# Expert stage: the first four keys' gates kept in SBUF, activations prefetched earlier, four fewer parked tiles

A Trainium2 kernel in raw Bass, reviewed for correctness before it was run.

## The reference

~~~python
import jax
import jax.numpy as jnp
from jax import lax
import numpy as np
D_MODEL = 1024
BATCH = 1
SEQ = 512
DEPTH = 1
CHUNK = 64
N_META = 16
Q_BLOCK = 128
A_HEADS = 8
A_HEAD_DIM = 64
A_KV_RANK = 128
IDX_HEADS = 8
IDX_DIM = 64
TOPK_MAX = 256
B_HEADS = 8
B_HEAD_DIM = 64
DECAY_LORA = 64
AAA_LORA = 64
GATE_LORA = 128
B_LNX_EPS = 64e-5
PEER_HEADS = 8
PEER_NKEYS = 128
PEER_QDIM = 256
PEER_HALF = PEER_QDIM // 2
PEER_TOPK = 16
PEER_EXPERTS = PEER_NKEYS * PEER_NKEYS
A_WIDTH = A_HEADS * A_HEAD_DIM
B_WIDTH = B_HEADS * B_HEAD_DIM
N_BRANCH = 2
A_SIZES = (A_WIDTH, A_KV_RANK, IDX_HEADS * IDX_DIM, IDX_DIM, IDX_HEADS)
B_SIZES = (B_WIDTH, B_WIDTH, B_WIDTH, DECAY_LORA, AAA_LORA, GATE_LORA)
B_COLS = sum(B_SIZES)
GATE_COLS = N_BRANCH * D_MODEL
IN_SIZES = A_SIZES + (B_COLS, GATE_COLS)
N_IN = sum(IN_SIZES)
LN_EPS = 1e-5
kernel_name = "hybrid_dsa_rwkv7_peer_block"
def _split(t, sizes):
    idx = np.cumsum(np.array(sizes))[:-1]
    return jnp.split(t, [int(i) for i in idx], axis=-1)
def _layernorm(x, g, b, eps=LN_EPS):
    xf = x.astype(jnp.float32)
    mu = jnp.mean(xf, axis=-1, keepdims=True)
    var = jnp.mean(jnp.square(xf - mu), axis=-1, keepdims=True)
    return ((xf - mu) * lax.rsqrt(var + eps) * g + b).astype(x.dtype)
def _rmsnorm(x, g, eps=1e-6):
    xf = x.astype(jnp.float32)
    return (xf * lax.rsqrt(jnp.mean(xf * xf, axis=-1, keepdims=True) + eps) * g).astype(x.dtype)
def _chunk_ids(n):
    t = jnp.arange(n, dtype=jnp.int32)
    return jnp.where(t < N_META, 0, 1 + (t - N_META) // CHUNK)
def _token_shift(p, mu):
    prev = jnp.pad(p, ((0, 0), (1, 0), (0, 0)))[:, :-1]
    return p + (prev - p) * mu
def _dsa_mixer(q, c_kv, q_idx, k_idx, w_idx, kv_norm_g, w_uk, w_uv, kidx_g, kidx_b, k_sel):
    Bn, T = q.shape[0], q.shape[1]
    c_kv = _rmsnorm(c_kv, kv_norm_g)
    k_idx = _layernorm(k_idx, kidx_g, kidx_b)
    q_abs = jnp.einsum('bthd,rhd->bthr', q, w_uk)
    cid = _chunk_ids(T)
    nblk = T // Q_BLOCK
    w_scale = (IDX_HEADS ** -0.5) * (IDX_DIM ** -0.5)
    att_scale = A_HEAD_DIM ** -0.5
    def blocks(a):
        return jnp.moveaxis(a.reshape((Bn, nblk, Q_BLOCK) + a.shape[2:]), 1, 0)
    def one_block(args):
        qa, qi, wi, qc = args
        logits = jnp.einsum('bqhd,bsd->bqhs', qi, k_idx).astype(jnp.float32)
        score = jnp.einsum('bqh,bqhs->bqs', wi.astype(jnp.float32) * w_scale, jax.nn.relu(logits))
        admissible = cid[None, :] <= qc[:, None]
        score = jnp.where(admissible[None], score, -jnp.inf)
        top_s, top_i = lax.top_k(score, k_sel)
        valid = jnp.isfinite(top_s)
        c_sel = jax.vmap(lambda c, i: c[i])(c_kv, top_i)
        s = jnp.einsum('bqhr,bqkr->bqhk', qa, c_sel).astype(jnp.float32) * att_scale
        s = jnp.where(valid[:, :, None, :], s, -jnp.inf)
        p = jax.nn.softmax(s, axis=-1).astype(c_sel.dtype)
        o_lat = jnp.einsum('bqhk,bqkr->bqhr', p, c_sel)
        return jnp.einsum('bqhr,rhd->bqhd', o_lat, w_uv)
    out = lax.map(one_block, (blocks(q_abs), blocks(q_idx), blocks(w_idx), cid.reshape(nblk, Q_BLOCK)))
    return jnp.moveaxis(out, 0, 1).reshape(Bn, T, A_WIDTH)
def _rwkv7_mixer(r, k, v, wl, al, gl, w0, w2, a0, a2, g2, k_k, k_a, r_k, lnx_g, lnx_b):
    Bn, T = r.shape[0], r.shape[1]
    H, N = B_HEADS, B_HEAD_DIM
    f32 = jnp.float32
    w_log = -jax.nn.softplus(-(w0 + jnp.tanh(wl) @ w2).astype(f32)) - 0.5
    decay = jnp.exp(-jnp.exp(w_log))
    a = jax.nn.sigmoid((a0 + al @ a2).astype(f32))
    g = jax.nn.sigmoid(gl) @ g2
    heads = lambda t: t.reshape(Bn, T, H, N).astype(f32)
    kk = heads(k * k_k)
    kk = kk * lax.rsqrt(jnp.sum(kk * kk, axis=-1, keepdims=True) + 1e-12)
    k = k * (1.0 + (a - 1.0) * k_a)
    rh, kh, vh, ah, dh = heads(r), heads(k), heads(v), heads(a), heads(decay)
    bh = kk * ah
    def step(S, inp):
        r_t, w_t, k_t, v_t, kk_t, b_t = inp
        sa = jnp.einsum('bhvk,bhk->bhv', S, -kk_t)
        S = S * w_t[:, :, None, :] + sa[..., None] * b_t[:, :, None, :] + v_t[..., None] * k_t[:, :, None, :]
        return S, jnp.einsum('bhvk,bhk->bhv', S, r_t)
    tm = lambda t: jnp.moveaxis(t, 1, 0)
    S0 = jnp.zeros((Bn, H, N, N), f32)
    _, y = lax.scan(step, S0, (tm(rh), tm(dh), tm(kh), tm(vh), tm(kk), tm(bh)))
    y = jnp.moveaxis(y, 0, 1)
    mu = jnp.mean(y, axis=-1, keepdims=True)
    var = jnp.mean(jnp.square(y - mu), axis=-1, keepdims=True)
    y = ((y - mu) * lax.rsqrt(var + B_LNX_EPS)).reshape(Bn, T, B_WIDTH) * lnx_g + lnx_b
    bonus = jnp.sum(rh * kh * r_k.reshape(H, N).astype(f32), axis=-1, keepdims=True) * vh
    y = (y + bonus.reshape(Bn, T, B_WIDTH)) * g
    return y.astype(r.dtype)
def _peer(x, wq, subkeys, u, v):
    Bn, T, D = x.shape
    n = Bn * T
    xf = x.reshape(n, D)
    q = (xf @ wq).reshape(n, PEER_HEADS, 2, PEER_HALF)
    s = jnp.einsum('nhpd,hpkd->nhpk', q, subkeys).astype(jnp.float32)
    s_top, i_top = lax.top_k(s, PEER_TOPK)
    cand = s_top[:, :, 0, :, None] + s_top[:, :, 1, None, :]
    cand_idx = i_top[:, :, 0, :, None] * PEER_NKEYS + i_top[:, :, 1, None, :]
    best_s, best_j = lax.top_k(cand.reshape(n, PEER_HEADS, -1), PEER_TOPK)
    expert = jnp.take_along_axis(cand_idx.reshape(n, PEER_HEADS, -1), best_j, axis=-1)
    gate = jax.nn.softmax(best_s, axis=-1)
    nblk = n // Q_BLOCK
    def one_block(args):
        xb, eb, gb = args
        h = jnp.einsum('nd,nhkd->nhk', xb, u[eb]).astype(jnp.float32)
        coef = (gb * jax.nn.gelu(h, approximate=False)).astype(xb.dtype)
        return jnp.einsum('nhk,nhkd->nd', coef, v[eb])
    out = lax.map(one_block, (xf.reshape(nblk, Q_BLOCK, D),
                              expert.reshape(nblk, Q_BLOCK, PEER_HEADS, PEER_TOPK),
                              gate.reshape(nblk, Q_BLOCK, PEER_HEADS, PEER_TOPK)))
    return out.reshape(Bn, T, D)
def setup_inputs(seed: int = 0) -> dict:
    key = jax.random.key(seed)
    ks = iter(jax.random.split(key, 40))
    f32 = jnp.float32
    L, D = DEPTH, D_MODEL
    beta = (8.0 * DEPTH) ** -0.25
    nrm = lambda shape, scale: jax.random.normal(next(ks), shape, f32) * scale
    uni = lambda shape: jax.random.uniform(next(ks), shape, f32)
    return {
        "x": nrm((BATCH, SEQ, D), 1.0),
        "meta": nrm((N_META, D), 1.0),
        "ln_in_g": 1.0 + nrm((D,), 0.02),
        "ln_in_b": nrm((D,), 0.02),
        "w_in": nrm((L, D, N_IN), D ** -0.5),
        "b_gate": nrm((L, GATE_COLS), 0.02),
        "a_kv_norm_g": 1.0 + nrm((L, A_KV_RANK), 0.02),
        "a_w_uk": nrm((L, A_KV_RANK, A_HEADS, A_HEAD_DIM), A_KV_RANK ** -0.5),
        "a_w_uv": nrm((L, A_KV_RANK, A_HEADS, A_HEAD_DIM), A_KV_RANK ** -0.5),
        "a_kidx_g": 1.0 + nrm((L, IDX_DIM), 0.02),
        "a_kidx_b": nrm((L, IDX_DIM), 0.02),
        "b_mu": uni((L, B_COLS)),
        "b_w0": -6.0 + 5.0 * uni((L, B_WIDTH)),
        "b_w2": nrm((L, DECAY_LORA, B_WIDTH), 0.1),
        "b_a0": nrm((L, B_WIDTH), 0.1),
        "b_a2": nrm((L, AAA_LORA, B_WIDTH), 0.1),
        "b_g2": nrm((L, GATE_LORA, B_WIDTH), GATE_LORA ** -0.5),
        "b_k_k": 0.85 + nrm((L, B_WIDTH), 0.02),
        "b_k_a": 1.0 + nrm((L, B_WIDTH), 0.02),
        "b_r_k": nrm((L, B_WIDTH), 0.1),
        "b_lnx_g": 1.0 + nrm((L, B_WIDTH), 0.02),
        "b_lnx_b": nrm((L, B_WIDTH), 0.02),
        "w_pa": nrm((L, A_WIDTH, D), beta * A_WIDTH ** -0.5),
        "w_pb": nrm((L, B_WIDTH, D), beta * B_WIDTH ** -0.5),
        "w_o": nrm((L, D, D), beta * D ** -0.5),
        "ln1_g": 1.0 + nrm((L, D), 0.02),
        "ln1_b": nrm((L, D), 0.02),
        "peer_wq": nrm((L, D, PEER_HEADS * PEER_QDIM), D ** -0.5),
        "peer_subkeys": nrm((L, PEER_HEADS, 2, PEER_NKEYS, PEER_HALF), PEER_HALF ** -0.5),
        "peer_u": nrm((L, PEER_EXPERTS, D), D ** -0.5),
        "peer_v": nrm((L, PEER_EXPERTS, D), beta),
        "ln2_g": 1.0 + nrm((L, D), 0.02),
        "ln2_b": nrm((L, D), 0.02),
    }
def reference(x, meta, ln_in_g, ln_in_b, w_in, b_gate, a_kv_norm_g, a_w_uk, a_w_uv, a_kidx_g, a_kidx_b,
              b_mu, b_w0, b_w2, b_a0, b_a2, b_g2, b_k_k, b_k_a, b_r_k, b_lnx_g, b_lnx_b,
              w_pa, w_pb, w_o, ln1_g, ln1_b, peer_wq, peer_subkeys, peer_u, peer_v, ln2_g, ln2_b):
    Bn, S, D = x.shape
    T = N_META + S
    T_pad = -(-T // Q_BLOCK) * Q_BLOCK
    k_sel = min(TOPK_MAX, S // 4)
    alpha = (2.0 * DEPTH) ** 0.25
    h = jnp.concatenate([jnp.broadcast_to(meta[None].astype(x.dtype), (Bn, N_META, D)), x,
                         jnp.zeros((Bn, T_pad - T, D), x.dtype)], axis=1)
    h = _layernorm(h, ln_in_g, ln_in_b)
    for l in range(DEPTH):
        p = h @ w_in[l]
        aq, ackv, aqi, aki, awi, bcols, gcols = _split(p, IN_SIZES)
        bcols = _token_shift(bcols, b_mu[l])
        br, bk, bv, bwl, bal, bgl = _split(bcols, B_SIZES)
        o_a = _dsa_mixer(aq.reshape(Bn, T_pad, A_HEADS, A_HEAD_DIM), ackv,
                         aqi.reshape(Bn, T_pad, IDX_HEADS, IDX_DIM), aki, awi,
                         a_kv_norm_g[l], a_w_uk[l], a_w_uv[l], a_kidx_g[l], a_kidx_b[l], k_sel)
        o_b = _rwkv7_mixer(br, bk, bv, bwl, bal, bgl, b_w0[l], b_w2[l], b_a0[l], b_a2[l], b_g2[l],
                           b_k_k[l], b_k_a[l], b_r_k[l], b_lnx_g[l], b_lnx_b[l])
        gates = jax.nn.sigmoid((gcols + b_gate[l]).astype(jnp.float32)).astype(h.dtype)
        mixed = gates[..., :D] * (o_a @ w_pa[l]) + gates[..., D:] * (o_b @ w_pb[l])
        h = _layernorm(alpha * h + mixed @ w_o[l], ln1_g[l], ln1_b[l])
        h = _layernorm(alpha * h + _peer(h, peer_wq[l], peer_subkeys[l], peer_u[l], peer_v[l]),
                       ln2_g[l], ln2_b[l])
    return h[:, N_META:T]
_drawn_inputs = setup_inputs
def setup_inputs(seed=0):
    import zlib
    import numpy as np
    out = dict(_drawn_inputs(seed))
    spreads = {}
    factors = {'b_gate': 7.603,
     'a_kv_norm_g': 6.764,
     'a_kidx_g': 4.771,
     'a_kidx_b': 5.097,
     'b_w2': 3.286,
     'b_a0': 3.575,
     'b_k_k': 5.366,
     'b_k_a': 4.524,
     'b_lnx_g': 4.699,
     'b_lnx_b': 4.804,
     'ln2_g': 2.907,
     'ln2_b': 2.743}
    for name, (base, spread) in spreads.items():
        noise = np.random.default_rng([zlib.crc32(name.encode()), seed]).standard_normal(out[name].shape)
        drawn = base * np.exp(spread * noise) if base else spread * noise
        out[name] = jnp.asarray(drawn.astype(out[name].dtype))
    for name, factor in factors.items():
        out[name] = (out[name] * factor).astype(out[name].dtype)
    return out
~~~

## The kernel before

This version passed the check below.

Parts that the change does not touch are left out, as marked.

~~~python
from contextlib import ExitStack
import numpy as np
import concourse.bass as bass
from concourse import mybir
F32 = mybir.dt.float32
BF16 = mybir.dt.bfloat16
F32R = mybir.dt.float32r
U32 = mybir.dt.uint32
ALU = mybir.AluOpType
ACT = mybir.ActivationFunctionType
AX = mybir.AxisListType
P = 128
D = 1024
KD = D // P
META, SEQ, CHUNK = 16, 512, 64
T = META + SEQ
NT = SEQ // P
HALF = T // 2
LN_EPS, RMS_EPS, KK_EPS, LNX_EPS = EPSILONS = 1e-5, 1e-6, 1e-12, 64e-5
ALPHA = 2.0 ** 0.25
HEADS, HD = 8, 64
PAIRS = HEADS * HD // P
KV = 128
TOPK = min(256, SEQ // 4)
ISCALE = HEADS ** -0.5 * HD ** -0.5
ASCALE = HD ** -0.5
EXPERT_KEYS, PEER_HEADS, PEER_TOPK = 128, 8, 16
LOT = 16
PICKS = PEER_HEADS * PEER_TOPK
DENSE = SEQ - P
LOTS = DENSE // LOT
BETWEEN = 16
PARKED = 4 * PEER_HEADS + BETWEEN + 2 * LOTS + 6
GATHER_RING = 8
MARK, FILL, LOW = -3.4e38, -3.3e38, -1.0e30
CT_QI, CT_KI, CT_CKV = 0, 4, 5
CT_R, CT_K, CT_V, CT_WA, CT_G = 6, 10, 14, 18, 19
CT_Q, CT_GATE = 20, 24
NCT = 40
PARTS = ((0, 0), (0, 1), (1, 0))
PW = T + 1
PARAMS = [("ln_in_g", 8), ("ln_in_b", 8), ("mu", 14), ("b_gate", 16), ("kv_g", 1), ("ki_g", 1), ("ki_b", 1),
          ("w0", 4), ("a0", 4), ("k_k", 4), ("k_a", 4), ("r_k", 4), ("lnx_g", 4), ("lnx_b", 4),
          ("ln1_g", 8), ("ln1_b", 8)]
PCOL, _n = {}, 0
for _name, _w in PARAMS:
    PCOL[_name] = _n
    _n += _w
NPARAM = _n
MASK_BELOW16, MASK_BELOW32, MASK_BELOW64, MASK_ABOVE16, MASK_ABOVE64, MASK_UPTO64, MASK_EYE = range(7)
TILES = [(0, META)] + [(META + P * i, P) for i in range(NT)]
WIDTH = [META + P * (i + 1) for i in range(NT)]
# ... lines 53 to 64 left out
def semaphores(nc, ctx, stage):
    made = []
    def sem(name):
        made.append(nc.alloc_semaphore(f"{stage}.{name}"))
# ... lines 69 to 74 left out
def build(nc, a, out):
    with ExitStack() as ctx:
        def sb(name, shape, dt=F32, at=None):
            return (at or ctx).enter_context(nc.sbuf_tensor(name, shape, dt))
        def semaphore(name, at=None):
            return (at or ctx).enter_context(nc.semaphore(name))
        ps = ctx.enter_context(nc.psum_tensor("ps", [P, 8, 512], F32))
# ... lines 82 to 91 left out
        dense = nc.dram_tensor("dense_gates", [LOTS, P, P * LOT], F32, kind="Internal").ap()
        gates_dram = nc.dram_tensor("branch_gates", [2 * KD, P, SEQ], F32, kind="Internal").ap()
        parked = nc.dram_tensor("parked_gelu", [PARKED, P, DENSE], F32, kind="Internal").ap()
# ... lines 95 to 119 left out
def project(nc, a, g):
# ... lines 121 to 124 left out
    PAIRS_ALL = NCT // 2
    KEPT = CT_GATE // 2
    INDEX = CT_R // 2
    OPERANDS = (CT_G + 1) // 2
    LOGITS_AFTER = (INDEX + 1, INDEX + 2, INDEX + 3, INDEX + 5)
    with ExitStack() as ctx:
        sb = lambda name, shape, dt=F32: ctx.enter_context(nc.sbuf_tensor(name, shape, dt))
# ... lines 132 to 162 left out
        TWO_BANKS = sum(HEADS for w in WIDTH if w <= 512)
# ... lines 164 to 235 left out
        def _(dve):
# ... lines 237 to 243 left out
            def moments(i):
# ... lines 245 to 248 left out
                settle()
                v_.bn_aggr(mv[0:n, i, :], stats[0:n, i, :, :]).then_inc(var_ready, 1)
            def normed(i):
                n = TILES[i][1]
# ... lines 253 to 407 left out
        def _(act):
            def high(s, j, landings, free=True):
                act.wait_ge(w_landed[j], landings * 16)
                if free:
                    act.wait_ge(tile_done, s - 1)
                nc.scalar.activation(w_hl[:, j, 0, :], w_staged[:, j, :], ACT.Copy).then_inc(w_high, 1)
            act.sem_inc(tile_read, 2)
            act.wait_ge(eps_made, len(EPSILONS))
# ... lines 416 to 421 left out
            def high_h(i):
                t0, n = TILES[i]
                act.wait_ge(hT_whole_v, i + 1)
                act.wait_ge(hT_whole_s, i + 1)
                nc.scalar.activation(hT_hl[:, 0, :, t0:t0 + n], whole[i % 2][:, :, 0:n], ACT.Copy).then_inc(hT_high, 1)
            def whole_h(i):
                n = TILES[i][1]
# ... lines 429 to 445 left out
            act.wait_ge(wiw_landed, 16)
            nc.scalar.activation(wi_hl[:, 0], wi_w[:, :, :], ACT.Copy).then_inc(wi_high, 1)
            whole_h(2)
            high_h(2)
# ... lines 450 to 463 left out
            def query_pair(i):
                for j in range(2):
                    high(i * 2 + (j + 2), j, i + 2)
                    act.wait_ge(tile_done, i * 2 + (j + 1))
                    nc.scalar.activation(p_all[:, i * 2 + j, 1 + META:PW], ps[:, 4 + 2 * j, :], ACT.Copy).then_inc(tile_read, 1)
            def gate_pair(i, with_next=True):
                for j in range(2):
# ... lines 471 to 481 left out
            def lows(first, last):
                for n in range(first, last):
# ... lines 484 to 489 left out
                    else:
                        nc.scalar.activation(in_halves(out_gate[:, c, :]), low_banks(n), ACT.Copy).then_inc(low_read, 1)
            def root_of(n, bank, scale, e):
                act.wait_ge(summed, (3, 2)[n])
# ... lines 494 to 504 left out
            act.wait_ge(wi_summed, 1)
            nc.scalar.activation(wi_by_head, ps[0:HEADS, 0, :], ACT.Copy).then_inc(wi_taken, 1)
            query_pair(1)
            pair(INDEX - 1)
# ... lines 509 to 686 left out
def attend(nc, a, g):
    ps, ident, p_all, attended, barred = g["ps"], g["ident"], g["p_all"], g["attended"], g["barred"]
    with ExitStack() as ctx:
        sb = lambda name, shape: ctx.enter_context(nc.sbuf_tensor(name, shape, F32))
# ... lines 691 to 756 left out
        def _(act):
            act.wait_ge(c_turned, 1)
            nc.scalar.activation(c_tok[:, 1:1 + NT, :], ps[:, 6, :].rearrange("p (b r) -> p b r", b=NT), ACT.Copy
                                 ).then_inc(c_copied, 1)
            nc.scalar.activation(c_tok[0:META, 0, :], ps[0:META, 7, 0:KV], ACT.Copy).then_inc(c_copied, 1)
            for h in range(HEADS):
                act.wait_ge(abs_done, h + 1)
                nc.scalar.activation(q_abs[:, h, :], ps[:, h % 4, :], ACT.Copy).then_inc(abs_copied, 1)
            def softmax(i, heads):
                for h in heads:
# ... lines 767 to 774 left out
            def take_lat(i, half):
# ... lines 776 to 778 left out
                nc.scalar.activation(lat[:, 4 * half:4 * half + 4, :], ps[:, 6, :].rearrange("p (h q) -> p h q", h=4),
                                     ACT.Copy).then_inc(lat_copied, 1)
            def take_out(i):
                act.wait_ge(out_done, i + 1)
                nc.scalar.activation(attended[:, :, P * i:P * (i + 1)], ps[:, 7, :].rearrange("p (j q) -> p j q", j=4),
                                     ACT.Copy).then_inc(out_copied, 1)
            softmax(0, range(HEADS))
            for i in range(NT):
                for u in range(units(i)):
# ... lines 788 to 790 left out
                    if n >= 3:
                        act.wait_ge(used, n - 2)
                    nc.scalar.activation(probT[0:m, n % 3, :], ps[0:m, 4 + n % 2, :], ACT.Copy).then_inc(turn_copied, 1)
                    if u:
                        softmax(i + 1, heads_at(i, u - 1))
# ... lines 796 to 891 left out
def scan_chunks(nc, a, g):
    ps = g["ps"]
    p_all, chunk_decay, masks = g["p_all"], g["chunk_decay"], g["masks"]
    with ExitStack() as ctx:
        sb = lambda name, shape: ctx.enter_context(nc.sbuf_tensor(name, shape, F32))
# ... lines 897 to 920 left out
        GRAMS = [(aT, bT, lambda d: [(low16, MASK_BELOW16), (low32, MASK_BELOW32), (low64, MASK_BELOW64)]),
# ... lines 922 to 925 left out
        NG = len(GRAMS)
        INV, EYE = "inv", "eye"
        STEPS = [(up16, low16, pw[0], "s", "copy", 0, 0),
# ... lines 929 to 942 left out
        THROUGH, X, U, S, Y = 3, 3, 5, 6, 7
# ... lines 944 to 1035 left out
        def _(act):
# ... lines 1037 to 1040 left out
            def take_y(tt):
                t0, n = TILES[tt]
                act.wait_ge(y_parts, 3 * tt + 1)
                nc.scalar.activation(aT[:, :, t0:t0 + n], ps[:, Y, :].rearrange("p (j t) -> p j t", j=PAIRS)[:, :, 0:n],
                                     ACT.Copy).then_inc(y_read, 1)
            for tt, (t0, n) in enumerate(TILES):
                w = min(n, CHUNK)
                past = chunks_of(tt - 1) if tt else []
                for i, (dst, bank) in enumerate(((v_tok, 0), (k_tok, 1), (b_tok, 2))):
                    act.wait_ge(turned, 3 * tt + i + 1)
                    nc.scalar.activation(dst[0:n, tt % 2, :], ps[0:n, bank, :], ACT.Copy).then_inc(tok_copied, 1)
                for i, (_, _, dst, engine, _, _, _) in enumerate(steps_of(tt)):
                    if engine == "s":
# ... lines 1054 to 1253 left out
def join(nc, a, g):
# ... lines 1255 to 1257 left out
    with ExitStack() as ctx:
        sb = lambda name, shape: ctx.enter_context(nc.sbuf_tensor(name, shape, F32))
# ... lines 1260 to 1288 left out
        def _(act):
# ... lines 1290 to 1292 left out
            def root_of(i):
                act.wait_ge(var_ready, i + 1)
                nc.scalar.activation(std[:, i:i + 1], mv[:, i, 1:2], ACT.Sqrt, bias=eps[:, 0:1]).then_inc(std_ready, 1)
            root_of(0)
            for i in range(NT):
# ... lines 1298 to 1352 left out
        def _(dve):
# ... lines 1354 to 1361 left out
            def take_branch(n):
                if n % KD == 0:
                    dve.wait_ge(gates_landed[n // KD], 16)
                dve.wait_ge(branch_done, n + 1)
                v_.tensor_tensor(gate(n), ps[:, 4 + n % 4, :], gate(n), ALU.mult).then_inc(branch_read, 1)
            take_branch(0)
            take_branch(1)
# ... lines 1369 to 1383 left out
            def mix(c):
                dve.wait_ge(branch_read, KD + c + 1)
                v_.tensor_tensor(gate(c), gate(c), gate(KD + c), ALU.add).then_inc(mixed_ready, 1)
            for c in range(KD):
                take_branch(KD + c)
# ... lines 1389 to 1397 left out
            for i in range(NT):
# ... lines 1399 to 1406 left out
                settle()
                v_.bn_aggr(mv[:, i, :], stats[:, i, :, :]).then_inc(var_ready, 1)
                dve.wait_ge(std_ready, i + 1)
                put(v_.reciprocal(rstd[:, i:i + 1], std[:, i:i + 1]))
# ... lines 1411 to 1437 left out
def peer(nc, a, g, out):
    ps, ident, h1T, h_hl, dense, parked = g["ps"], g["ident"], g["h1T"], g["h_hl"], g["dense"], g["parked"]
    h_tok, gathering, eps = g["h_tok"], g["gathering"], g["eps"]
    NP = PEER_HEADS * PEER_TOPK
    K = PEER_TOPK
    PER_HEAD = 6
    QUERIES = 2 * PEER_HEADS
    TOPK_TILES = PEER_HEADS * PER_HEAD
    FIRST_LOT = TOPK_TILES + BETWEEN
    TILES_A_LOT = 2
    FIRST_BEHIND = FIRST_LOT + LOTS * TILES_A_LOT
    GATES_AT = BETWEEN - 4
    FOUR = 4
    FOURS = LOTS * LOT // FOUR
    PARTS3 = 3
    RING = 4
    BY_POOL = FIRST_LOT
    DEEP = 2 * RING
    LOOP, COEFS, HLS = 8, 4, 3
    TILES_D = DENSE // P
    FRESH = EXPERT_KEYS - PARKED
    LEAD = 2
    V_AT, U_AT, s = {}, {}, QUERIES + PARKED
    for k in range(EXPERT_KEYS):
        if k + LEAD < EXPERT_KEYS and k + LEAD >= PARKED:
            U_AT[k + LEAD] = s
            s += 1
        V_AT[k] = s
        s += 1
    STREAMED = s
    BEHIND = PARKED - (4 * PEER_HEADS + BETWEEN + 2 * LOTS)
    DOTS_A_LOT, DOTS_BEHIND = 2, 3
    used_behind = [DOTS_A_LOT * LOTS + DOTS_BEHIND * (n + 1) for n in range(BEHIND)]
    EARLY = used_behind[-1]
    A_PARKED = 1.1
    BEFORE_FRESH = EARLY + int(A_PARKED * PARKED)
    used_by = [EARLY + int(A_PARKED * (k + 1)) if k < PARKED else
               min(2 * PICKS, BEFORE_FRESH + -(-(2 * PICKS - BEFORE_FRESH) * (k + 1 - PARKED) // (FRESH - HLS)))
               for k in range(EXPERT_KEYS)]
    DOTTED = next(k for k in range(EXPERT_KEYS) if used_by[k] >= PICKS)
    used_by[DOTTED] = PICKS
    def expert_of(s):
        return s // PER_HEAD * (PER_HEAD - 2) + (s % PER_HEAD - 2) if s < TOPK_TILES else s - QUERIES
    def place_of(s):
        return s % RING if s < QUERIES + PARKED else (s - QUERIES - PARKED + RING) % DEEP
    def before_in_place(s):
        return s - DEEP if s >= QUERIES + PARKED + DEEP else max(
            n for n in range(QUERIES + PARKED) if n < s and n % RING == place_of(s))
    landings = {}
    for s in range(STREAMED):
        landings[s] = 1 + sum(place_of(n) == place_of(s) for n in range(s))
    def freed_by(s):
        s -= RING
        if s < QUERIES + PARKED:
            return "tile", s + 2
        for k in V_AT:
            if V_AT[k] == s:
                return "sum", k + 1
            if U_AT.get(k) == s:
                return "tile", QUERIES + k + 2
    def source(s):
        for at, table in ((V_AT, a["v"]), (U_AT, None)):
            for k, n in at.items():
                if n == s:
                    return a["stream"][QUERIES + k] if table is None else table[k]
    with ExitStack() as ctx:
        sb = lambda name, shape, dt=F32, at=ctx: at.enter_context(nc.sbuf_tensor(name, shape, dt))
        sem = semaphores(nc, ctx, "peer")
        staged = sb("w_staged", [P, RING, KD * P])
        w_hl = sb("w_hl", [P, RING, 2, KD * P], F32R)
        free = h1T.rearrange("p k t -> p (k t)")
        act_out = free[:, 2048:3072].rearrange("p (j t) -> p j t", j=2)
        qT = free[:, 3072:4096].rearrange("p (j t) -> p j t", j=2)
        stage = [staged[:, j, :] for j in range(RING)] + [free[:, 1024 * j:1024 * (j + 1)] for j in (1, 3, 0, 2)]
        top = sb("top", [P, 2, NT, K])
        top_at = sb("top_at", [P, 2, NT, K], U32)
        keys = sb("keys", [P, 2, NT, K])
        best = sb("best6", [P, NT, K])
        best_at = sb("best_at", [P, NT, K], U32)
        split_at = sb("split_at", [P, 2, NT, K], U32)
        place = sb("place", [P, 2, NT, K])
        picks = sb("picks", [P, 3, NT, NP])
        gateT = sb("gateT", [P, DENSE])
        gate_parts = sb("gate_parts", [P, FOURS, PARTS3, FOUR], BF16)
        picks_b = sb("picks_b", [P, 2, DENSE], BF16)
        small = sb("small", [P, NT * PEER_HEADS])
        count16, count128 = sb("count16", [P, K]), sb("count128", [P, P, 2], BF16)
        with ExitStack() as first:
            sub_keys = sb("sub_keys", [P, 2 * PEER_HEADS, P], at=first)
            s_head = sb("s_head", [P, 2, 2, NT, P], at=first)
            cand = sb("cand", [P, NT, K * K], at=first)
            is_place = sb("is_place", [P, 2, NT, K, K], at=first)
        with ExitStack() as second:
            lot = sb("lot", [P, 2, P, LOT], at=second)
            hot1 = sb("hot1", [P, RING, PARTS3, 2, P, 2], BF16, at=second)
            hot2 = sb("hot2", [P, RING, 2, P, 2], BF16, at=second)
            is_key = sb("is_key", [P, 2, 2, P, 2], BF16, at=second)
        with ExitStack() as third:
            gates = sb("gates", [P, 2, LOTS, LOOP * LOT], at=third)
            coef_hl = sb("coef_hl", [P, HLS, 2, DENSE], F32R, at=third)
            coefs = sb("coef", [P, COEFS, DENSE], at=third)
            coef = [coefs[:, j, :] for j in range(COEFS)]
            stats, mv, std, rstd = (sb("stats2", [P, NT, 2, 6], at=third), sb("mv2", [P, NT, 2], at=third),
                                    sb("std2", [P, NT], at=third), sb("rstd2", [P, NT], at=third))
        g_row, b_row = g["rows_g"][:, 0, :], g["rows_g"][:, 1, :]
        g2_row, b2_row = staged[:, 0, :], staged[:, 1, :]
        rows_landed, rows_order = sem("rows_landed"), sem("rows_order")
        landed = [sem(f"w_landed{j}") for j in range(DEEP)]
        h_high, h_low = sem("h_high"), sem("h_low")
        w_high, w_low, late_low = sem("w_high"), sem("w_low"), sem("late_low")
        tile_done, gelu_made = sem("tile_done"), sem("gelu_made")
        act_parked = [sem(f"act_parked{j}") for j in range(2)]
        keys_landed, counted = sem("sub_keys_landed"), sem("counted")
        q_copied, s_done, s_copied, topped = (sem(n) for n in ("q_copied", "s_done", "s_copied", "topped"))
        order_sem, softmax_sem = sem("dve_order6"), sem("softmax_order")
        lowered, raised, gates_ready, picks_turned, picks_copied = (
            sem(n) for n in ("lowered", "raised", "gates_ready", "picks_turned", "picks_copied"))
        gate_split, compared = sem("gate_split"), sem("compared")
        hot_ready, four_done, four_copied = sem("hot_ready"), sem("four_done"), sem("four_copied")
        lot_stored = [sem(f"lot_stored{j}") for j in range(2)]
        act_landed = [sem(f"act_landed{j}") for j in range(COEFS)]
        gates_landed = [sem(f"gates_landed{j}") for j in range(2)]
        coef_high, coef_low, weighed, sum_done = sem("coef_high"), sem("coef_low"), sem("weighed"), sem("sum_done")
        ln_order, var_ready, std_ready, row_landed, ready = (
            sem(n) for n in ("dve_order7", "var2", "std2_ready", "row2_landed", "out_ready"))
        few_gelu, few_weighed = sem("few_gelu"), sem("few_weighed")
        stored = sem("out_stored")
        block = ctx.enter_context(nc.Block())
        tile_bank = lambda n, is_query: n % 2 if is_query else 2 + n % 2
        @block.sync
        def _(sp):
            def load(s, j):
                sp.dma_start(staged[:, j % RING, :], a["stream"][s]).then_inc(landed[j % RING], 16)
            def load_late(s):
                j = place_of(s)
                if j < RING:
                    sp.wait_ge(late_low, before_in_place(s) - BY_POOL + 1)
                elif s >= QUERIES + PARKED + DEEP:
                    sp.wait_ge(late_low, s - DEEP - BY_POOL + 1)
                sp.dma_start(stage[j], source(s) if s >= QUERIES + PARKED else a["stream"][s]).then_inc(landed[j], 16)
            def load_from(first, end):
                for s in range(first, min(end, STREAMED)):
                    load_late(s)
            def load_gates(i):
                if i >= 2:
                    sp.wait_ge(weighed, LOOP * (i - 1))
                sp.dma_start(gates[:, i % 2], dense[:, :, LOOP * LOT * i:LOOP * LOT * (i + 1)].rearrange("l p k -> p l k")
                             ).then_inc(gates_landed[i % 2], 16)
            def load_parked(k):
                if k >= COEFS:
                    sp.wait_ge(coef_low, k - COEFS + 1)
                sp.wait_ge(act_parked[k % 2], 16 * (k // 2 + 2))
                sp.dma_start(coef[k % COEFS], parked[k]).then_inc(act_landed[k % COEFS], 16)
            for j in range(RING):
                load(j, j)
            sp.dma_start(g_row, a["ln1_g"].partition_broadcast(P)).then_inc(rows_landed, 16)
            sp.dma_start(b_row, a["ln1_b"].partition_broadcast(P)).then_inc(rows_landed, 16)
            sp.dma_start(sub_keys[:, :, :], a["sub_keys"]).then_inc(keys_landed, 16)
            with sp.Fori(0, BY_POOL // 8) as i:
                for j in range(8):
                    sp.wait_ge(w_low, i * 8 + (j + 1))
                    load(i * 8 + (j + RING), j)
            for n in range(LOTS):
                if n == LOTS - 2:
                    load_from(QUERIES + PARKED, QUERIES + PARKED + 3)
                first = FIRST_LOT + TILES_A_LOT * n + RING
                load_from(first, min(first + TILES_A_LOT, QUERIES + PARKED))
                sp.wait_ge(four_copied, 4 * (n + 1))
                sp.dma_start(dense[n], lot[:, n % 2, :, :].rearrange("p k n -> p (k n)")).then_inc(lot_stored[n % 2], 16)
            load_from(FIRST_BEHIND + RING, QUERIES + PARKED)
            for j in range(2):
                sp.wait_ge(lot_stored[j], 16 * (LOTS // 2))
            load_gates(0)
            for k in range(COEFS):
                load_parked(k)
            for j in range(2):
                sp.wait_ge(act_parked[j], 16 * (PARKED // 2 + 1))
            load_from(QUERIES + PARKED + 3, QUERIES + PARKED + DEEP)
            for k in range(EXPERT_KEYS):
                if k + LEAD in U_AT:
                    load_from(U_AT[k + LEAD] + DEEP, U_AT[k + LEAD] + DEEP + 1)
                load_from(V_AT[k] + DEEP, V_AT[k] + DEEP + 1)
                if k == 1:
                    load_gates(1)
                if k % LOOP == LOOP - 3 and LOOP < k < EXPERT_KEYS - LOOP:
                    load_gates(k // LOOP + 1)
                if k + COEFS < PARKED:
                    load_parked(k + COEFS)
            sp.wait_ge(late_low, STREAMED - BY_POOL)
            sp.dma_start(g2_row, a["ln2_g"].partition_broadcast(P)).then_inc(row_landed, 16)
            sp.dma_start(b2_row, a["ln2_b"].partition_broadcast(P)).then_inc(row_landed, 16)
            for t in range(NT):
                sp.wait_ge(ready, t + 1)
                sp.dma_start(out[0, P * t:P * (t + 1), :], h_tok[:, t, :]).then_inc(stored, 16)
            sp.wait_ge(stored, 16 * NT)
        @block.gpsimd
        def _(pool):
            nc.gpsimd.iota(count16[:, :], [[1, K]], 0, 0, allow_small_or_imprecise_dtypes=True).then_inc(counted, 1)
            nc.gpsimd.iota(count128[:, :, :], [[1, P], [0, 2]], 0, 0, allow_small_or_imprecise_dtypes=True).then_inc(counted, 1)
            def low(s, j):
                pool.wait_ge(w_high, s + 1)
                nc.gpsimd.tensor_tensor(w_hl[:, j % RING, 1, :], staged[:, j % RING, :],
                                        w_hl[:, j % RING, 0, :].bitcast(F32), ALU.subtract).then_inc(w_low, 1)
            with pool.Fori(0, BY_POOL // 8) as i:
                for j in range(8):
# ... lines 1643 to 1647 left out
        def _(act):
# ... lines 1649 to 1653 left out
            def high(s, j, landings, free=True):
                act.wait_ge(landed[j % RING], landings * 16)
                if free:
                    act.wait_ge(tile_done, s - 2)
                nc.scalar.activation(w_hl[:, j % RING, 0, :], staged[:, j % RING, :], ACT.Copy).then_inc(w_high, 1)
            def gelu(s, n, m, turn, bank):
                act.wait_ge(tile_done, s + 2)
# ... lines 1661 to 1664 left out
            for k in range(KD):
                nc.scalar.activation(h_hl[:, 0, k, :], h1T[:, k, :], ACT.Copy).then_inc(h_high, 1)
                if k == 3:
                    high(0, 0, 1, free=False)
# ... lines 1669 to 1671 left out
            with act.Fori(0, PEER_HEADS // 2) as i:
                for j in range(2 * PER_HEAD):
                    r, m = j // PER_HEAD, j % PER_HEAD
                    high(i * (2 * PER_HEAD) + (j + 3), j + 3, i * 3 + ((j + 3) // RING + 1))
                    if m < 2:
                        act.wait_ge(tile_done, i * (2 * PER_HEAD) + (j + 2))
                        nc.scalar.activation(qT[:, m, :], ps[:, tile_bank(m, True), :], ACT.Copy).then_inc(q_copied, 1)
                        continue
                    n = 4 * r + m - 2
                    gelu(i * (2 * PER_HEAD) + j, i * 8 + n, n, i * 4 + (n // 2 + 1), tile_bank(n, False))
                    if m == 3:
                        act.wait_ge(topped, i * 2 + (r + 1))
                        for x in range(2):
                            act.wait_ge(s_done, i * 4 + (2 * r + x + 1))
                            nc.scalar.activation(s_head[:, r, x], ps[:, 4 + 2 * r + x, :].rearrange("p (t k) -> p t k", t=NT),
                                                 ACT.Copy).then_inc(s_copied, 1)
            def high_of(s):
                if s < STREAMED:
                    what, n = freed_by(s)
                    act.wait_ge(landed[place_of(s)], 16 * landings[s])
                    act.wait_ge(tile_done if what == "tile" else sum_done, n)
                    nc.scalar.activation(w_hl[:, s % RING, 0, :], stage[place_of(s)], ACT.Copy).then_inc(w_high, 1)
            def expert(s, behind=False):
                high_of(s + 3)
                n = expert_of(s)
                gelu(s, n, n, n // 2 + 1, n % 2 if behind else tile_bank(n, False))
            for j in range(BETWEEN):
                expert(TOPK_TILES + j)
                if j == GATES_AT - 3:
                    act.wait_ge(lowered, 1)
                    nc.scalar.activation(picks[:, 2], picks[:, 2], ACT.Exp).then_inc(raised, 1)
            def copy(n, q):
                act.wait_ge(four_done, 4 * n + q + 1)
                nc.scalar.activation(lot[:, n % 2, :, FOUR * q:FOUR * (q + 1)].rearrange("p k n -> p n k"),
                                     ps[:, 4 + q, :].rearrange("p (n k) -> p n k", n=FOUR), ACT.Copy
                                     ).then_inc(four_copied, 1)
            for n in range(LOTS):
                if n >= 2:
                    act.wait_ge(lot_stored[n % 2], 16 * (n // 2))
                s = FIRST_LOT + TILES_A_LOT * n
                expert(s)
                copy(n, 0)
                copy(n, 1)
                expert(s + 1)
                copy(n, 2)
                copy(n, 3)
            for s in range(FIRST_BEHIND, QUERIES + PARKED):
                expert(s, behind=True)
            def high_coef(k):
                act.wait_ge(weighed, k + 1)
                if k >= HLS:
                    act.wait_ge(sum_done, k - HLS + 1)
                nc.scalar.activation(coef_hl[:, k % HLS, 0, :], coef[k % COEFS], ACT.Copy).then_inc(coef_high, 1)
            for k in range(EXPERT_KEYS):
                if k >= PARKED:
                    act.wait_ge(tile_done, QUERIES + k + 2)
                    act.wait_ge(coef_low, k - COEFS + 1)
                    nc.scalar.activation(coef[k % COEFS], ps[:, k % 2, 0:DENSE], ACT.Gelu).then_inc(gelu_made, 1)
                high_coef(k)
                if k + LEAD in U_AT:
                    high_of(U_AT[k + LEAD] + 3)
                high_of(V_AT[k] + 3)
                if k == DOTTED:
                    act.wait_ge(gathering["used"], PICKS)
                    nc.scalar.activation(gathering["hidden"][:, :], gathering["hidden"][:, :], ACT.Gelu).then_inc(few_gelu, 1)
            for t in range(NT):
                act.wait_ge(var_ready, t + 1)
                nc.scalar.activation(std[:, t:t + 1], mv[:, t, 1:2], ACT.Sqrt, bias=eps[:, 0:1]).then_inc(std_ready, 1)
        @block.tensor
        def _(pe):
            pe.sem_inc(tile_done, 1)
            def tile(s, j, bank, width, low, before, first=False):
# ... lines 1744 to 1747 left out
                for k in range(KD):
                    if first:
                        pe.wait_ge(h_low, k + 1)
                    for part in range(2):
                        nc.tensor.matmul(ps[:, bank, 0:width], w_hl[:, j % RING, 0, P * k:P * (k + 1)],
                                         h_hl[:, part, k, lo:SEQ], start=(k == 0 and part == 0), stop=False)
                pe.wait_ge(*low)
# ... lines 1755 to 1782 left out
            for j in range(BETWEEN):
                if j == GATES_AT:
                    pe.wait_ge(s_copied, QUERIES + 4)
                    pe.wait_ge(gates_ready, 1)
                    for x in range(3):
# ... lines 1788 to 1792 left out
            def four(u):
                q = u % 4
                if u >= 4:
                    pe.wait_ge(four_copied, u - 3)
                pe.wait_ge(hot_ready, u + 1)
                for n in range(FOUR):
# ... lines 1799 to 1812 left out
            def sums(k, tiles=range(TILES_D)):
# ... lines 1814 to 1816 left out
                if k == 0:
                    pe.wait_ge(four_copied, FOURS)
                    pe.wait_ge(gelu_made, PARKED - BEHIND + 2)
                for t in tiles:
                    for n, (c, v) in enumerate(((0, 0), (0, 1), (1, 0))):
# ... lines 1822 to 1835 left out
        def _(dve):
# ... lines 1837 to 1907 left out
            v_.scalar_tensor_tensor(gathering["index"][:, :], picks[:, 0, 0, :], float(EXPERT_KEYS), picks[:, 1, 0, :],
                                    ALU.mult, ALU.add).then_inc(gathering["picked"], 1)
            v_.tensor_copy(small[:, :], gate[:, :, 0]).then_inc(softmax_sem, 1)
            dve.wait_ge(softmax_sem, 1)
            wide = small[:, :].unsqueeze(2).broadcast_to([P, NT * PEER_HEADS, K])
            v_.tensor_tensor(gate, gate, wide, ALU.subtract).then_inc(lowered, 1)
            dve.wait_ge(raised, 1)
            v_.tensor_reduce(small[:, :], gate, AX.X, ALU.add).then_inc(softmax_sem, 1)
            dve.wait_ge(softmax_sem, 2)
            v_.reciprocal(small[:, :], small[:, :]).then_inc(softmax_sem, 1)
            dve.wait_ge(softmax_sem, 3)
            v_.tensor_tensor(gate, gate, wide, ALU.mult).then_inc(gates_ready, 1)
            dve.wait_ge(gates_ready, 1)
            v_.tensor_copy(gathering["gate"][:, :], picks[:, 2, 0, :]).then_inc(softmax_sem, 1)
            for x in range(3):
                dve.wait_ge(picks_turned, x + 1)
# ... lines 1924 to 1932 left out
            def four(u):
                r, now = u % RING, slice(FOUR * u, FOUR * (u + 1))
                count = count128[:, :, :].unsqueeze(1).broadcast_to([P, 2, P, 2])
                pairs = lambda x: picks_b[:, x, now].rearrange("p (m n) -> p m n", n=2).unsqueeze(2).broadcast_to([P, 2, P, 2])
                if u >= RING:
                    dve.wait_ge(four_done, u - RING + 1)
                v_.tensor_tensor(is_key[:, u % 2], count, pairs(0), ALU.is_equal).then_inc(compared, 1)
                v_.tensor_tensor(hot2[:, r], count, pairs(1), ALU.is_equal)
# ... lines 1941 to 1946 left out
            def low(s):
                if s < STREAMED:
                    dve.wait_ge(w_high, s + 1)
                    v_.tensor_tensor(w_hl[:, s % RING, 1, :], stage[place_of(s)],
                                     w_hl[:, s % RING, 0, :].bitcast(F32), ALU.subtract).then_inc(late_low, 1)
            low(BY_POOL)
            for n in range(LOTS):
                four(4 * n)
                four(4 * n + 1)
                low(BY_POOL + TILES_A_LOT * n + 1)
                four(4 * n + 2)
                four(4 * n + 3)
                low(BY_POOL + TILES_A_LOT * (n + 1))
                for x in range(DOTS_A_LOT * n, DOTS_A_LOT * (n + 1)):
                    dot_rows(nc, dve, h_tok, gathering, x)
            for n in range(BEHIND):
                low(FIRST_BEHIND + n + 1)
                for x in range(used_behind[n] - DOTS_BEHIND, used_behind[n]):
                    dot_rows(nc, dve, h_tok, gathering, x)
            def weigh(k):
                if k % LOOP == 0:
                    dve.wait_ge(gates_landed[k // LOOP % 2], 16 * (k // LOOP // 2 + 1))
                if k < PARKED:
                    dve.wait_ge(act_landed[k % COEFS], 16 * (k // COEFS + 1))
                else:
                    dve.wait_ge(gelu_made, k + 3)
                x = coef[k % COEFS].rearrange("p (l n) -> p l n", l=LOTS)
                at = LOT * (k % LOOP)
                v_.tensor_tensor(x, x, gates[:, k // LOOP % 2, :, at:at + LOT], ALU.mult).then_inc(weighed, 1)
            def low_coef(k):
                dve.wait_ge(coef_high, k + 1)
                v_.tensor_tensor(coef_hl[:, k % HLS, 1, :], coef[k % COEFS],
                                 coef_hl[:, k % HLS, 0, :].bitcast(F32), ALU.subtract).then_inc(coef_low, 1)
            for k in range(EXPERT_KEYS):
                weigh(k)
                if k + LEAD in U_AT:
                    low(U_AT[k + LEAD] + 1)
                low(V_AT[k] + 1)
                low_coef(k)
                for n in range(used_by[k - 1] if k else EARLY, used_by[k]):
                    if n < PICKS:
                        dot_rows(nc, dve, h_tok, gathering, n)
                        continue
                    if n == PICKS:
                        dve.wait_ge(few_gelu, 1)
                        v_.tensor_tensor(gathering["hidden"][:, :], gathering["hidden"][:, :], gathering["gate"][:, :],
                                         ALU.mult).then_inc(few_weighed, 1)
                        v_.tensor_scalar(h_tok[:, 0, :], h_tok[:, 0, :], ALPHA, None, ALU.mult).then_inc(few_weighed, 1)
# ... lines 1995 to 1998 left out
            def normed(t):
                dve.wait_ge(std_ready, t + 1)
                put(v_.reciprocal(rstd[:, t:t + 1], std[:, t:t + 1]))
                settle()
                put(v_.tensor_scalar(h_tok[:, t, :], h_tok[:, t, :], mv[:, t, 0:1], rstd[:, t:t + 1],
                                     ALU.subtract, ALU.mult))
                settle()
# ... lines 2006 to 2009 left out
            for t in range(NT):
# ... lines 2011 to 2018 left out
                settle()
                v_.bn_aggr(mv[:, t, :], stats[:, t, :, :]).then_inc(var_ready, 1)
                if t == 1:
                    dve.wait_ge(row_landed, 32)
# ... lines 2023 to 2025 left out
_OUT_SHAPE = (1, SEQ, D)
def lay_out(v):
    w = v["w_in"][0]
    A = HEADS * HD
# ... lines 2030 to 2058 left out
def kernel(**inputs):
# ... lines 2060 to 2063 left out
    for name, x in lay_out({k: np.asarray(x) for k, x in inputs.items()}).items():
        arrays[f"in_{name}"] = np.ascontiguousarray(x)
        args[name] = nc.dram_tensor(f"in_{name}", x.shape, mybir.dt.from_np(x.dtype), kind="ExternalInput").ap()
    out = nc.dram_tensor("out_0", _OUT_SHAPE, F32, kind="ExternalOutput").ap()
# ... lines 2068 to 2070 left out
~~~

## The change

The change shortens the wait between building the dense gates and the weighted sums over experts. ACT copies the gates of the first four keys out of each lot into the spent `picks` buffer, so `weigh` can start on chip without the DRAM round trip. The scratch layout moves `coefs` past the end of the lot buffers, so the first parked activations can be loaded while the last lots are still being built. Four fewer activations are parked, and the ring loads for places 0 to 3 are issued earlier.

~~~diff
--- before.py
+++ after.py
@@ -29,9 +29,9 @@
 PICKS = PEER_HEADS * PEER_TOPK
 DENSE = SEQ - P
 LOTS = DENSE // LOT
 BETWEEN = 16
-PARKED = 4 * PEER_HEADS + BETWEEN + 2 * LOTS + 6
+PARKED = 4 * PEER_HEADS + BETWEEN + 2 * LOTS + 2
 GATHER_RING = 8
 MARK, FILL, LOW = -3.4e38, -3.3e38, -1.0e30
 CT_QI, CT_KI, CT_CKV = 0, 4, 5
 CT_R, CT_K, CT_V, CT_WA, CT_G = 6, 10, 14, 18, 19
@@ -1453,8 +1453,9 @@
     RING = 4
     BY_POOL = FIRST_LOT
     DEEP = 2 * RING
     LOOP, COEFS, HLS = 8, 4, 3
+    ON_CHIP = 4
     TILES_D = DENSE // P
     FRESH = EXPERT_KEYS - PARKED
     LEAD = 2
     V_AT, U_AT, s = {}, {}, QUERIES + PARKED
@@ -1516,8 +1517,9 @@
         best_at = sb("best_at", [P, NT, K], U32)
         split_at = sb("split_at", [P, 2, NT, K], U32)
         place = sb("place", [P, 2, NT, K])
         picks = sb("picks", [P, 3, NT, NP])
+        first_gates = picks[:, :, :, :].rearrange("p x t n -> p (x t n)").rearrange("p (l k) -> p l k", l=LOTS)
         gateT = sb("gateT", [P, DENSE])
         gate_parts = sb("gate_parts", [P, FOURS, PARTS3, FOUR], BF16)
         picks_b = sb("picks_b", [P, 2, DENSE], BF16)
         small = sb("small", [P, NT * PEER_HEADS])
@@ -1534,12 +1536,13 @@
             is_key = sb("is_key", [P, 2, 2, P, 2], BF16, at=second)
         with ExitStack() as third:
             gates = sb("gates", [P, 2, LOTS, LOOP * LOT], at=third)
             coef_hl = sb("coef_hl", [P, HLS, 2, DENSE], F32R, at=third)
+            stats, mv, std, rstd = (sb("stats2", [P, NT, 2, 6], at=third), sb("mv2", [P, NT, 2], at=third),
+                                    sb("std2", [P, NT], at=third), sb("rstd2", [P, NT], at=third))
+            sb("beside", [P, 192], at=third)
             coefs = sb("coef", [P, COEFS, DENSE], at=third)
             coef = [coefs[:, j, :] for j in range(COEFS)]
-            stats, mv, std, rstd = (sb("stats2", [P, NT, 2, 6], at=third), sb("mv2", [P, NT, 2], at=third),
-                                    sb("std2", [P, NT], at=third), sb("rstd2", [P, NT], at=third))
         g_row, b_row = g["rows_g"][:, 0, :], g["rows_g"][:, 1, :]
         g2_row, b2_row = staged[:, 0, :], staged[:, 1, :]
         rows_landed, rows_order = sem("rows_landed"), sem("rows_order")
         landed = [sem(f"w_landed{j}") for j in range(DEEP)]
@@ -1560,8 +1563,9 @@
         coef_high, coef_low, weighed, sum_done = sem("coef_high"), sem("coef_low"), sem("weighed"), sem("sum_done")
         ln_order, var_ready, std_ready, row_landed, ready = (
             sem(n) for n in ("dve_order7", "var2", "std2_ready", "row2_landed", "out_ready"))
         few_gelu, few_weighed = sem("few_gelu"), sem("few_weighed")
+        first_kept = sem("first_kept")
         stored = sem("out_stored")
         block = ctx.enter_context(nc.Block())
         tile_bank = lambda n, is_query: n % 2 if is_query else 2 + n % 2
         @block.sync
@@ -1599,21 +1603,22 @@
                     load(i * 8 + (j + RING), j)
             for n in range(LOTS):
                 if n == LOTS - 2:
                     load_from(QUERIES + PARKED, QUERIES + PARKED + 3)
+                    for k in range(COEFS):
+                        load_parked(k)
                 first = FIRST_LOT + TILES_A_LOT * n + RING
                 load_from(first, min(first + TILES_A_LOT, QUERIES + PARKED))
                 sp.wait_ge(four_copied, 4 * (n + 1))
                 sp.dma_start(dense[n], lot[:, n % 2, :, :].rearrange("p k n -> p (k n)")).then_inc(lot_stored[n % 2], 16)
             load_from(FIRST_BEHIND + RING, QUERIES + PARKED)
+            load_from(QUERIES + PARKED + RING, QUERIES + PARKED + DEEP)
             for j in range(2):
                 sp.wait_ge(lot_stored[j], 16 * (LOTS // 2))
             load_gates(0)
-            for k in range(COEFS):
-                load_parked(k)
             for j in range(2):
                 sp.wait_ge(act_parked[j], 16 * (PARKED // 2 + 1))
-            load_from(QUERIES + PARKED + 3, QUERIES + PARKED + DEEP)
+            load_from(QUERIES + PARKED + 3, QUERIES + PARKED + RING)
             for k in range(EXPERT_KEYS):
                 if k + LEAD in U_AT:
                     load_from(U_AT[k + LEAD] + DEEP, U_AT[k + LEAD] + DEEP + 1)
                 load_from(V_AT[k] + DEEP, V_AT[k] + DEEP + 1)
@@ -1707,15 +1712,19 @@
                                      ).then_inc(four_copied, 1)
             for n in range(LOTS):
                 if n >= 2:
                     act.wait_ge(lot_stored[n % 2], 16 * (n // 2))
+                    act.wait_ge(first_kept, n - 1)
                 s = FIRST_LOT + TILES_A_LOT * n
                 expert(s)
                 copy(n, 0)
                 copy(n, 1)
                 expert(s + 1)
                 copy(n, 2)
                 copy(n, 3)
+                act.wait_ge(four_copied, 4 * (n + 1))
+                nc.scalar.activation(first_gates[:, n, :].rearrange("p (k t) -> p k t", k=ON_CHIP), lot[:, n % 2, 0:ON_CHIP, :],
+                                     ACT.Copy).then_inc(first_kept, 1)
             for s in range(FIRST_BEHIND, QUERIES + PARKED):
                 expert(s, behind=True)
             def high_coef(k):
                 act.wait_ge(weighed, k + 1)
@@ -1963,17 +1972,20 @@
                 low(FIRST_BEHIND + n + 1)
                 for x in range(used_behind[n] - DOTS_BEHIND, used_behind[n]):
                     dot_rows(nc, dve, h_tok, gathering, x)
             def weigh(k):
-                if k % LOOP == 0:
+                if k == 0:
+                    dve.wait_ge(first_kept, LOTS)
+                if k == ON_CHIP or k and k % LOOP == 0:
                     dve.wait_ge(gates_landed[k // LOOP % 2], 16 * (k // LOOP // 2 + 1))
                 if k < PARKED:
                     dve.wait_ge(act_landed[k % COEFS], 16 * (k // COEFS + 1))
                 else:
                     dve.wait_ge(gelu_made, k + 3)
                 x = coef[k % COEFS].rearrange("p (l n) -> p l n", l=LOTS)
                 at = LOT * (k % LOOP)
-                v_.tensor_tensor(x, x, gates[:, k // LOOP % 2, :, at:at + LOT], ALU.mult).then_inc(weighed, 1)
+                gate = first_gates if k < ON_CHIP else gates[:, k // LOOP % 2]
+                v_.tensor_tensor(x, x, gate[:, :, at:at + LOT], ALU.mult).then_inc(weighed, 1)
             def low_coef(k):
                 dve.wait_ge(coef_high, k + 1)
                 v_.tensor_tensor(coef_hl[:, k % HLS, 1, :], coef[k % COEFS],
                                  coef_hl[:, k % HLS, 0, :].bitcast(F32), ALU.subtract).then_inc(coef_low, 1)
~~~

## The check

The check is the build for the chip, then a run in the instruction-level simulator with its race detector on. The run must end, and the outputs must be finite and agree with the reference within bounds. The ways it can end:

A. it passes
B. a data race: two accesses to the same memory (SBUF, PSUM or DRAM) that nothing orders, a PSUM bank conflict among them
C. a semaphore race: a wait that different increments can meet, or an increment or clear that is not ordered with a wait and can change what the wait sees
D. deadlock or hang: instructions wait on each other for ever, whether the build finds the cycle, the simulator stops, or the run times out
E. NaN or inf turns up in an output or on the way
F. wrong values: finite, but they differ from the reference by more than the check allows
G. a read of memory that was never written or still holds another tile's data, or an access out of bounds
H. the build refuses the kernel: no space, an operand or instruction that the hardware rules do not allow, or a check of the builder such as low-precision accumulation
I. the chip stops the program with an error

## The review, before the run

**Constants.** LOTS = 24 and PARKED = 98, so QUERIES + PARKED = 114, FIRST_BEHIND = 112 and BEHIND = 2. PARKED falls by 4, so its value modulo RING and its parity are unchanged. The place and bank formulas keep their phase.

**Scratch overlay, in bytes per partition.**
- `second`: `lot` is 0–16383, `hot1` runs to 28671, `hot2` to 32767 and `is_key` to 34815.
- `third`: `gates` is 0–24575 and `coef_hl` runs to 33791. The statistics take 256 bytes and `beside` 768, so `coefs` starts at 34816 or above.
- That is not before the end of `second`, so `load_parked` at `n == LOTS - 2` does not touch the lots. The stack grows by about 768 bytes; total SBUF use is not visible, so a small space risk remains.

**`picks` reused as `first_gates`.** 3·4·128 = 1536 = 24·64, so the shape fits.
- Earlier readers are the PE transposes, the DVE index work, the softmax work on DVE and ACT, and the copy to `gathering["gate"]`.
- They all precede `hot_ready`, then `four_done`, then ACT's copies. ACT's first write is therefore ordered after them.
- The layout (key, then token) matches `at = LOT * (k % LOOP)`.

**`first_kept`.** It gets 24 increments. `weigh(0)` waits for 24. Reuse of `lot` by ACT waits for n − 1, which covers lot n − 2. The read itself follows `act.wait_ge(four_copied, 4 * (n + 1))`. All of these are correct.

**`gates_landed`.** The first waits fall at k = 4 (16), k = 8 (16 on the other semaphore) and k = 16 (32). `load_gates(2)` waits for `weighed` ≥ 8. These are correct.

**Ring loads.** s = 118..121 go to places 0..3 and wait for `late_low` of 49, 50, 47 and 48. s = 117 lands on `act_out` and still follows the `act_parked` waits. `high_of(117)` runs at k = 0. No cycle was found.

**Gather pacing.** EARLY = 54 and DOTTED = 67. `few_gelu` is awaited at k = 68, after ACT raises it. This is consistent.

**Least trusted: `load_gates(0)` against the new read of `lot`.** Before the change, after the copies, only the store DMA read `lot`, and `lot_stored` covered that. Now ACT also reads `lot[:, n % 2, 0:ON_CHIP, :]`.
- For n = 23 that read is `lot[:, 1, 0:4, :]`, bytes 8192–8447.
- `load_gates(0)` writes `gates[:, 0]`, bytes 0–12287, which covers them.

The latest waits SP has passed before that DMA are these:
- `four_copied` ≥ 96. ACT raises this in `copy(23, 3)`, which comes before the `first_kept` activation.
- `lot_stored[j]` ≥ 192. This is completion of store DMAs that depend only on `four_copied`.
- `late_low` ≥ 50. This is DVE's `low(113)`, which needs `w_high` ≥ 114. ACT raises that in `high_of(113)` inside `expert(110)`, at the start of trip 23.

None of these follows ACT's last `first_kept`. SP never waits on `first_kept`. The `act_parked` wait for 16·50 would cover it through `expert(112)` and `expert(113)`, but it stands after `load_gates(0)`.

For n = 22 the read precedes trip 23's copies on ACT, so it is ordered. Only the last lot is exposed.

In time, the small ACT copy probably finishes long before the store DMA completes and the load begins, so values would likely be right. A detector that asks for an ordering edge should still report the write after an unordered read. The missing line is an SP wait for `first_kept` ≥ LOTS before `load_gates(0)`.

**Numerics.** The copy is fp32 to fp32, so results are unchanged.

Chances: A 16%, B 73%, C 1%, D 2%, E 1%, F 2%, G 1%, H 4%, I 0%.

Forecast: B

## The result

The version failed with a data race.

~~~text
RaceCondition: Single-core race (core 0)
WRITE(gates) without proper synchronization with prior op READ(lot) which is Activation instruction #867, but this WRITE is only synchronized with Activation instructions through #866. The current op is SDMA packets on HWDGE queue of SP (qSPDynamicHW) engines 0,1,2,3,4,5,6,7,8,9,10,11,12,13,14,15 (#211 on engine 0).
Prior Instruction I-10020 : ACT Activation wait:S[peer.four_copied]>=96 out=[dt.float32@picks_set+1472:[[1536, 128], [1, 64]]] in=[dt.float32@lot_set+2048:[[4096, 128], [1, 64]], 0, 1, 0] func=ActivationFunctionType.Copy  update:S[peer.first_kept]++1
Current Instruction I-7287 :  SP DMACopy wait:S[peer.lot_stored1]>=192 out=[dt.float32@gates_set:[[6144, 128], [128, 24], [1, 128]]] in=[dt.float32@dense_gates_set:[[2048, 128], [262144, 24], [1, 128]]] queue=qSPDynamicHW mode=Copy oob_is_err=True cce_op=AluOpType.bypass single_packet=False ant_dge_precooked=True  update:S[peer.gates_landed0]+=16
~~~

## The repair

A later version passed the same check. Against the failing version:

~~~diff
--- before.py
+++ after.py
@@ -1608,18 +1608,19 @@
                         load_parked(k)
                 first = FIRST_LOT + TILES_A_LOT * n + RING
                 load_from(first, min(first + TILES_A_LOT, QUERIES + PARKED))
                 sp.wait_ge(four_copied, 4 * (n + 1))
                 sp.dma_start(dense[n], lot[:, n % 2, :, :].rearrange("p k n -> p (k n)")).then_inc(lot_stored[n % 2], 16)
             load_from(FIRST_BEHIND + RING, QUERIES + PARKED)
             load_from(QUERIES + PARKED + RING, QUERIES + PARKED + DEEP)
             for j in range(2):
                 sp.wait_ge(lot_stored[j], 16 * (LOTS // 2))
+            sp.wait_ge(first_kept, LOTS)
             load_gates(0)
             for j in range(2):
                 sp.wait_ge(act_parked[j], 16 * (PARKED // 2 + 1))
             load_from(QUERIES + PARKED + 3, QUERIES + PARKED + RING)
             for k in range(EXPERT_KEYS):
                 if k + LEAD in U_AT:
                     load_from(U_AT[k + LEAD] + DEEP, U_AT[k + LEAD] + DEEP + 1)
                 load_from(V_AT[k] + DEEP, V_AT[k] + DEEP + 1)
                 if k == 1:
~~~

## Why

**Two names for the same bytes.** `lot` is the first tensor of the `second` stack and `gates` the first of the `third`, which opens after the `second` has closed. Both therefore start at the same SBUF address. In each partition, `lot` takes bytes 0–16383 from there and `gates[:, 0]` takes bytes 0–12287.

**The new reader.** Before the change, once a lot had been built, the shown code read it only with the store into `dense[n]`. SP waits for those stores through `lot_stored`, so `load_gates(0)` could safely write over the lots. The change adds a second reader on ACT, `nc.scalar.activation(first_gates[:, n, :]...`, whose source is `lot[:, n % 2, 0:ON_CHIP, :]`. It signals `first_kept`. DVE waits for that in `weigh(0)`, and ACT waits for it before refilling a lot slot. SP does not wait for it anywhere.

**Which trip.** The message gives the ACT output as `picks_set+1472`. Each lot takes 64 elements of `first_gates`, and 1472 / 64 = 23, so this is the last trip. The input `lot_set+2048` is the start of `lot[:, 1]`. Its 64 elements are bytes 8192–8447. The DMA writes 24 × 128 = 3072 elements from the start of `gates`, which covers those bytes.

**What SP had waited for.**
- `four_copied` ≥ 96 is met by `copy(n, 3)` of the last trip. In ACT's code that call stands just before the new activation. This agrees with the message: ordered through #866, while the read is #867.
- `lot_stored` ≥ 192 on each semaphore means 12 stores have completed. The stores themselves depend on `four_copied`, so they say nothing about the new activation. The message shows the DMA carrying the `lot_stored1` wait.
- The highest `late_low` wait before this load is 50. It leads back to `high_of(113)` at the start of the same ACT trip, which is also before the read.

So the final store and the ACT copy both start from `four_copied` = 96, and SP follows only the store. The previous lot's read is safe, because it precedes the last trip's copies in ACT's order.

**The repair.** It adds one line, `sp.wait_ge(first_kept, LOTS)`, directly before `load_gates(0)`. ACT raises `first_kept` once on completion of each of 24 activations, so the value 24 is reached only when the last ACT read of `lot` has finished. SP issues in order, so the load now follows every such read. This is a real ordering edge and cures the fault rather than hiding it.

The wait cannot close a cycle through this load. ACT's last `first_kept` needs the last trip's copies and expert tiles, and none of these needs `load_gates(0)`. The repaired run ended and passed. The other lines of the repair's diff are unchanged context.

**What had no part in it.** The repaired version keeps the smaller `PARKED`, the `beside` padding, the earlier `load_parked` calls, the moved ring loads and the reuse of `picks`. It passes, so none of these is a fault under this check.

**Not settled.** The report stops at the missing order. It does not show whether any output would have changed. Moving `load_gates(0)` below the `act_parked` waits might also order it, but the lines that raise that semaphore are left out, and this was not run.

## On a chip

Harm is possible but unlikely: by the code's addresses, a late ACT copy would take lot 16's gates for the first four keys in place of lot 23's, giving finite wrong values. By the Trainium skill's "SBUF — State Buffer" and "ScalarE: Activation LUTs", the store SP waits for has a fixed cost near 2 µs, while a 64-element activation takes about a quarter of a microsecond, so the copy would normally finish first. Nothing enforces that, and no chip run is shown.

## The review in hindsight

The forecast was right, and it named the pair of accesses that the tool reported.

The deciding step was to lay `second` and `third` out in bytes and then ask what the latest SP waits before `load_gates(0)` prove about ACT. The review traced `four_copied` to `copy(23, 3)`, "which comes before the `first_kept` activation", and found that `lot_stored` hangs on the same semaphore. The message's #866 and #867 agree with exactly that.

It narrowed the exposure to the last lot, which the offsets 1472 and 2048 confirm. It also gave the missing line, SP waiting for `first_kept` ≥ LOTS before the load, and this is the repair.

It judged the values likely right in time yet still chose the race, since the detector asks for an ordering edge. The places it closed stayed clean in the repaired run.

## What to carry to other kernels

When a change adds a reader to a buffer, list every later writer of those bytes, including tensors of another name laid over them after a scope closes. Check that each such write is ordered after the new reader's completion, by a signal raised at or after that completion. A wait on the reader's input, or on another engine's reader or a DMA that started from the same signal, does not cover it. Check the last trip separately, because no following trip on the reader's engine orders it.
